# A change to a kernel

A Trainium2 kernel in raw Bass. Each change is traced through the code before it is run; then its result is given, and at the end why.

## The inputs

From the reference program:

~~~python
D_MODEL = 1024
BATCH = 1
SEQ = 256
DEPTH = 2
N_META = 16
CONV_GROUPS = 8
CONV_GROUP_DIM = 64
D_CONV = CONV_GROUPS * CONV_GROUP_DIM
CONV_WIDTH = 3
MLA_HEADS = 8
QK_NOPE = 64
QK_ROPE = 32
V_HEAD = 64
Q_LORA = 256
KV_LORA = 128
D_MLA = MLA_HEADS * V_HEAD
ROPE_BASE = 10000.0
Q_BLOCK = 128
NEG_INF = -1e30
D_FF = 2816
N_BRANCH = 2
ALPHA = (2 * DEPTH) ** 0.25
BETA = (8 * DEPTH) ** -0.25
LN_EPS = 1e-5
RMS_EPS = 1e-6
IN_SPLITS = (D_CONV, D_CONV, D_CONV, Q_LORA, KV_LORA, QK_ROPE, D_MODEL, D_MODEL)
D_IN = sum(IN_SPLITS)
CHUNK = 64
N_BRANCH_2 = 3
POOL_GROUPS = 4
POOL_GW = 128
POOL_W = POOL_GROUPS * POOL_GW
POOL_WINDOWS = (2, 4, 8, 16)
ML_HEADS = 4
ML_DH = 128
ML_W = ML_HEADS * ML_DH
CONV_W = 4
FOX_HEADS = 8
FOX_DH = 64
FOX_W = FOX_HEADS * FOX_DH
N_EXPERTS = 8
TOP_K = 2
D_FF_EXPERT = 3584
MOE_BLOCK = 128
NORM_EPS = 1e-6
IN_SIZES = (POOL_W, ML_W, ML_W, ML_W, ML_W, ML_HEADS, ML_HEADS, FOX_W, FOX_W, FOX_W, FOX_HEADS, N_BRANCH_2 * D_MODEL)
def setup_inputs(seed=0):
    out = dict(first_inputs(seed))
    for name, value in second_inputs(seed + 1).items():
        if name != "x":
            out[name + "_2"] = value
    return out
def setup_inputs(seed=0):
    import zlib
    import numpy as np
    out = dict(_drawn_inputs(seed))
    spreads = {}
    factors = {'mix_b_gate': 8.0,
     'q_norm_g': 8.0,
     'kv_norm_g': 6.786,
     'ml_b_i_2': 64.0,
     'moe_b_router_2': 3.671}
    for name, (base, spread) in spreads.items():
        noise = np.random.default_rng([zlib.crc32(name.encode()), seed]).standard_normal(out[name].shape)
        drawn = base * np.exp(spread * noise) if base else spread * noise
        out[name] = __import__('jax').numpy.asarray(drawn.astype(out[name].dtype))
    for name, factor in factors.items():
        out[name] = (out[name] * factor).astype(out[name].dtype)
    return out
~~~

## The kernel

This version passes the check below. Parts that the changes do not touch are left out, as marked.

~~~python
from contextlib import ExitStack
import numpy as np
import concourse.bass as bass
from concourse import mybir
F32 = mybir.dt.float32
F16 = mybir.dt.float16
BF16 = mybir.dt.bfloat16
U32 = mybir.dt.uint32
I32 = mybir.dt.int32
ALU = mybir.AluOpType
ACT = mybir.ActivationFunctionType
AX = mybir.AxisListType
P = 128
D = 1024
KC = D // P
SEQ = 256
META = 16
T1 = SEQ + META
T2 = SEQ
DEPTH = 2
# ... lines 21 to 23 left out
EC = FFE // P
# ... lines 25 to 33 left out
WS = 64.0
UNW = 1.0 / WS
SLOTS = 4
AHEAD = 2
TOGETHER = 5
# ... lines 39 to 42 left out
UNIT = 16 * P
# ... lines 44 to 57 left out
        self.first, self.units, self.size, self.base, self.after, self.gates = first, units, size, base, after, gates
# ... lines 59 to 62 left out
    for name, units, size, who, outputs, up in rows:
# ... lines 64 to 96 left out
S1, L_UNITS, L_VEC, L_ACT, L_GATES = schedule(ROWS1, 0, 0, 0, 0, [UNIT, UNIT])
S20, g_, v_, a_, s_ = schedule(MIX2 + DENSE2, DEPTH * L_UNITS, DEPTH * L_VEC, DEPTH * L_ACT, DEPTH * L_GATES, [UNIT, UNIT])
V_LAYER1 = v_
# ... lines 100 to 107 left out
C1 = {"ln_g": 0, "ln_b": 24, "gate_b": 48, "conv": 64, "q_g": 76, "kv_g": 78}
N1 = 79
C2 = {"mix_g": 0, "pool_s": 8, "conv": 12, "ml_g": 44, "ffn_g": 48}
N2 = 56
# ... lines 112 to 126 left out
def over_units(eng, phase, quads, body, loop=True):
# ... lines 128 to 136 left out
def over_units_ahead(eng, phase, quads, split, take, loop=True):
# ... lines 138 to 151 left out
    for u in range(trips * SLOTS, phase.units):
        late = u + AHEAD - phase.units
# ... lines 154 to 163 left out
def allocate(nc, ctx):
# ... lines 165 to 173 left out
    k.x_hi = sb("x_hi", [P, KC, T1], F16)
    k.x_lo = sb("x_lo", [P, KC, T1], F16)
    k.sq = sb("sq", [P, KC, T1], F32)
    ff = sb("ff", [P, EC * T2], F32)
    k.a_hi1 = ff[:, 0:FC * T1 // 2].bitcast(F16).rearrange("p (c t) -> p c t", t=T1)
    k.a_lo1 = ff[:, FC * T1 // 2:FC * T1].bitcast(F16).rearrange("p (c t) -> p c t", t=T1)
    k.a_hi2 = ff[:, 0:EC * T2 // 2].bitcast(F16).rearrange("p (c t) -> p c t", t=T2)
    k.a_lo2 = ff[:, EC * T2 // 2:EC * T2].bitcast(F16).rearrange("p (c t) -> p c t", t=T2)
    k.a_hi3 = ff[:, 0:EC * P // 2].bitcast(F16).rearrange("p (c t) -> p c t", t=P)
    k.a_lo3 = ff[:, EC * P // 2:EC * P].bitcast(F16).rearrange("p (c t) -> p c t", t=P)
    n = HEADS1 * T1
# ... lines 185 to 190 stand in the diff
    k.mix1 = mix[:, 0:32 * T1].rearrange("p (c t) -> p c t", t=T1)
    k.vt1 = mix[:, 32 * T1:32 * T1 + 3 * 512].rearrange("p (b n) -> p b n", n=512)
# ... lines 193 to 216 left out
    k.prod = sb("prod", [P, 2, T1], F32)
    k.merged = k.sq[:, 0:2, :]
    k.tmp = sb("tmp", [P, 3, T1], F32)
# ... lines 220 to 241 left out
    k.std = k.sq[:, 6:8, :]
    k.rstd = sb("rstd", [P, 2, T1], F32)
# ... lines 244 to 248 left out
    k.bias = sb("bias", [P, 2, 12], F32)
# ... lines 250 to 260 left out
    k.gates = sb("gates", [P, 2, EXPERTS], F32)
# ... lines 262 to 271 left out
    k.col = sb("col", [P, N1], F32)
    k.rows2 = sb("rows2", [N2, DEPTH, P], F32)
    k.col2 = sb("col2", [P, DEPTH, N2], F32)
    k.pscale = sb("pscale", [P, DEPTH, 4], F32)
    k.ident = sb("ident", [P, P], F32)
    k.tri = sb("tri", [P, P], F32)
    k.mask = sb("mask", [P, 3 * P], F32)
    k.mean_w = sb("mean_w", [P, P], F32)
# ... lines 280 to 292 left out
    k.eps = sb("eps", [P, 3], F32)
    k.warm = sb("warm", [P, 1], F32)
    k.ps = ctx.enter_context(nc.psum_tensor("ps", [P, 8, 512], F32))
# ... lines 296 to 300 left out
    k.unit_done = sem("unit_done")
    k.vec_evac = sem("vec_evac")
    k.act_evac = sem("act_evac")
# ... lines 304 to 313 left out
    k.h_ready = sem("h_ready")
    k.first_summed = sem("first_summed")
    k.squares_summed = sem("squares_summed")
    k.rest_summed = sem("rest_summed")
    k.wo_half = sem("wo_half")
    k.wo_half_out = sem("wo_half_out")
# ... lines 320 to 322 left out
    k.ln_scaled = sem("ln_scaled")
    k.rms_scaled = sem("rms_scaled")
    k.x_hi_ready = sem("x_hi_ready")
    k.x_ready = sem("x_ready")
# ... lines 327 to 377 left out
    k.rms_squared = sem("rms_squared")
    k.rms_mean = sem("rms_mean")
    k.rms_std = sem("rms_std")
# ... lines 381 to 407 left out
    k.rows2_loaded = sem("rows2_loaded")
    k.cols2_turned = sem("cols2_turned")
    k.cols2_ready = sem("cols2_ready")
# ... lines 411 to 417 left out
def sp_program(sp, k, i, out):
    def slot(g, q, shape_a, src_a, shape_b=None, src_b=None):
# ... lines 420 to 422 left out
        lo = 0
# ... lines 424 to 429 left out
    def up(phase, q, w_gate, w_up, gate0, up0):
        def unit(trip, j, g, q):
            u = (trip * SLOTS + j) * P
            slot(g, q, (KC, P), chunks(w_gate, 0, KC, u + gate0, P), (KC, P), chunks(w_up, 0, KC, u + up0, P))
        over_units(sp, phase, q, unit)
    def down(phase, q, w, fc):
        half, part = fc // 2, fc // 4
# ... lines 437 to 443 left out
    def wide(phase, q, w, col):
        def unit(trip, j, g, q):
            c = col(trip, j)
            slot(g, q, (KC // 2, 256), chunks(w, 0, KC // 2, c, 256), (KC // 2, 256), chunks(w, KC // 2, KC // 2, c, 256))
        over_units(sp, phase, q, unit)
# ... lines 449 to 523 left out
    sp.wait_ge(k.merged_ready, 2 * DEPTH * KC)
# ... lines 525 to 529 left out
def act_program(act, k, i, out):
    def split(g, q, size):
        s = g % SLOTS
        act.wait_ge(k.loaded[s], (q + g // SLOTS) * 32 + 32)
        if size == 12 * P:
            layer = 0 if g < S21["values"].first else 1
            first = (S20, S21)[layer]["branch"].first
            act.wait_ge(k.fox_loaded[s], (q + (g - first) // SLOTS + 2 * layer) * 16 + 16)
        act.wait_ge(k.unit_done, q * SLOTS + (g + 1))
        act.activation(k.w_hi[:, s, 0:size], k.w32[:, s, 0:size], ACT.Copy, scale=WS).then_inc(k.hi_ready, 1)
    def unit_used(g, q):
        act.wait_ge(k.unit_done, q * SLOTS + (g + 1 + SLOTS))
    def up(phase, q, vec0, gates0, t, ahead=0, b0=None):
        def take_at(base):
            def take(trip, j, g, q):
                o = trip * SLOTS + j
                unit_used(g, q)
                act.wait_ge(k.vec_evac, vec0 + o + (base + 1))
                act.activation(k.silu[:, j % 2, 0:t], k.ps[:, 2 * (j % 2), 0:t], ACT.Silu, scale=UNW).then_inc(k.silu_ready, 1)
# ... lines 549 to 555 stand in the diff
    def ahead_only(phase, q):
        over_units_ahead(act, phase, q, split, lambda trip, j, g, q: None)
    def root_ready():
        act.activation(k.warm[:, :], k.eps[:, 0:1], ACT.Sqrt)
    def square(c):
        act.activation(k.sq[:, c, :], k.h[:, c, :], ACT.Square).then_inc(k.ln_squared, 1)
# ... lines 562 to 565 left out
    def down_norm(n, phase, q, vec0, between=None):
        def take(trip, j, g, q):
            u = trip * SLOTS + j
            if u == SHIFT_STEP and between is not None:
                between()
            if u == SHIFT_STEP + 1:
                early_squares(n)
            if u > SHIFT_STEP and u % 2 == 1:
                c = u // 2
                if c == KC - 1:
                    root_ready()
                act.wait_ge(k.vec_evac, vec0 + phase.base + 2 + c + 1)
                square(c)
        over_units_ahead(act, phase, q, split, take, loop=False)
    def wo_norm(n, l, q, vec0):
        phase = S1["wo"]
# ... lines 582 to 584 left out
        act.wait_ge(k.vec_evac, vec0 + phase.base + 2 + 3)
        square(4)
        square(5)
        act.wait_ge(k.wo_half_out, l + 1)
# ... lines 589 to 618 stand in the diff
            act.activation(k.x_hi[:, m, 0:t], k.prod[:, m % 2, 0:t], ACT.Copy, scale=0.5 * UNW)
            if m >= 2:
                act.wait_ge(k.merged_ready, done0 + m - 1)
            act.activation(k.merged[:, m % 2, 0:t], k.prod[:, m % 2, 0:t], ACT.Copy, scale=0.5 * UNW).then_inc(k.merged_hi, 1)
        for m in range(KC):
            late = m + AHEAD - KC
# ... lines 625 to 631 left out
    def softmax_norm(b, queries, keys, pr=k.pr):
        act.activation(pr[0:queries, b, 0:keys], pr[0:queries, b, 0:keys], ACT.Copy, scale=k.stat[0:queries, b, 2:3]).then_inc(k.probs_ready, 1)
# ... lines 634 to 639 left out
    for c in range(KC):
        act.wait_ge(k.turned, c + 1)
        act.activation(k.h[:, c, :], k.ps[:, 4 + c % 4, 0:T1], ACT.Copy).then_inc(k.turned_out, 1)
    act.drain()
    act.sem_inc(k.h_ready, 1)
    split(1, 0, UNIT)
    for l in range(DEPTH):
        q, vec0, act0, gates0 = l * (L_UNITS // SLOTS), l * L_VEC, l * L_ACT, l * L_GATES
        act.wait_ge(k.vec_turned, l + 1)
        for name, src, n in (("ln_g", i["ln_g"][l].rearrange("i (c p) -> (i c) p", p=P), 24),
                             ("ln_b", i["ln_b"][l].rearrange("i (c p) -> (i c) p", p=P), 24),
                             ("gate_b", i["mix_b_gate"][l].rearrange("i (c p) -> (i c) p", p=P), 16),
                             ("conv", i["conv_w"][l].rearrange("i (c p) -> (i c) p", p=P), 12),
# ... lines 653 to 659 stand in the diff
            act.activation(k.col[:, :], k.ps[:, 6, 0:N1], ACT.Copy).then_inc(k.vec_ready, 1)
            act.drain()
        down_norm(l * 3, S1["down1"], q, vec0, take_vectors)
        layer_norm(l * 3, C1["ln_b"], q, S1["win"].first)
        def take_columns(u, b):
            act.activation(k.mix1[:, 2 * u:2 * u + 2, :], k.ps[:, b:b + 2, 0:T1], ACT.Copy, scale=UNW).then_inc(k.act_evac, 1)
        win, mid, side = S1["win"], S1["mid"], S1["side"]
        for u in range(win.units):
            late = u + AHEAD - win.units
            if u == 2:
                residual(C1["ln_b"])
            if u >= 2:
                split(win.first + u + AHEAD, q, win.size if late < 0 else win.after[late])
            if u == LAT_SQUARED:
                act.drain()
                act.activation(k.sq[:, 0:3, :], k.mix1[:, 12:15, :], ACT.Square).then_inc(k.lat_squared, 1)
            if u == LAT_ROOT:
                act.wait_ge(k.lat_mean, l + 1)
                act.activation(k.std[:, 0, :], k.ps[:, 4, 0:T1], ACT.Sqrt, bias=k.eps[:, 1:2], scale=float(D) / 256)
                act.activation(k.std[:, 1, :], k.ps[:, 5, 0:T1], ACT.Sqrt, bias=k.eps[:, 1:2], scale=float(D) / 128).then_inc(k.lat_std, 1)
            if u == LAT_HI:
                act.wait_ge(k.lat_normed, l + 1)
                act.activation(k.y_hi[:, 2, 0:3, :], k.sq[:, 3:6, :], ACT.Copy).then_inc(k.lat_hi, 1)
# ... lines 683 to 760 left out
        pair_high(3)
        take_side(8, 1)
        merge(S1["branch"], q, l * KC, T1)
# ... lines 764 to 794 stand in the diff
        def take_small(trip, j, g, q):
            unit_used(g, q)
            act.activation(k.gp[:, :, :], k.ps[:, 0:2, 0:16], ACT.Copy, scale=UNW).then_inc(k.act_evac, 1)
        over_units_ahead(act, s["small"], 0, split, take_small)
        def take_values(trip, j, g, q):
            if j == 0:
# ... lines 801 to 805 left out
                act.activation(k.ge[:, :, :], k.gl[:, :, :], ACT.Ln, bias=1.0).then_inc(k.gate_ln, 1)
# ... lines 807 to 900 left out
        act.activation(k.y_hi[:, 1, :, 0:T2], k.sq[:, 0:4, 0:T2], ACT.Copy).then_inc(k.ml_hi, 1)
        split(s["branch"].first + 1, 0, 12 * P)
        take_gated(12)
# ... lines 904 to 915 stand in the diff
        act.wait_ge(k.e_loaded[s], q * (16 * E_UNITS // E_SLOTS) + (16 * (u // E_SLOTS) + 16))
        act.wait_ge(k.unit_done, q * E_UNITS + (E_FIRST + SLOTS + u + 1 - E_SLOTS))
        act.activation(k.e_hi[s], k.e_w32[s], ACT.Copy, scale=WS).then_inc(k.hi_ready, 1)
    act.activation(k.warm[:, :], k.eps[:, 0:1], ACT.Exp)
    act.wait_ge(k.unit_done, E_FIRST + SLOTS)
# ... lines 921 to 925 left out
    act.activation(k.xt_hi[:, :, :], k.ps[:, 0:4, :].rearrange("p (b c) n -> p b (c n)", b=2), ACT.Copy).then_inc(k.xt_hi_ready, 1)
    def take_gathered(n):
        act.wait_ge(k.hi_gathered, n + 1)
        act.activation(k.x_hi[:, :, 0:P], k.ps[:, 0:2, :].rearrange("p b (c s) -> p (b c) s", s=P), ACT.Copy).then_inc(k.xe_hi_ready, 1)
    def expert(r, e, last):
        q = e + r * EXPERTS
        def take(u):
            b = u // 4 % 2
            if u < UP_UNITS and u % 4 == 1:
                act.wait_ge(k.unit_done, q * E_UNITS + (E_FIRST + SLOTS + u + 1))
                act.wait_ge(k.vec_evac, q * BLOCKS + (E_VEC + 2 + u // 4 - 1))
                act.activation(k.e_silu[:, b, :], k.ps[:, 2 * b, :], ACT.Silu, scale=UNW).then_inc(k.silu_ready, 1)
            if u == UP_UNITS:
                act.activation(k.gate_now[:, :], k.slot_gate[:, bass.ds(e, 1)], ACT.Copy)
            if u == HI_TAKEN and not last:
                take_gathered(q + 1)
            if u == E_UNITS - 1:
                act.wait_ge(k.unit_done, q * E_UNITS + (E_FIRST + SLOTS + E_UNITS))
                act.wait_ge(k.sum_added_to, e + (r * (EXPERTS + 1) + 1))
                act.activation(k.d_hi, k.ps[:, 2:4, :].rearrange("p b n -> p (b n)"), ACT.Copy, scale=k.gate_now[:, 0:1]).then_inc(k.down_hi_ready, 1)
# ... lines 946 to 970 left out
def vec_program(vec, k, i, out):
    def split(g, q, size):
        s = g % SLOTS
        vec.wait_ge(k.hi_ready, q * SLOTS + (g + 1))
        vec.scalar_tensor_tensor(k.w_lo[:, s, 0:size], k.w32[:, s, 0:size], WS, k.w_hi[:, s, 0:size],
                                 ALU.mult, ALU.subtract).then_inc(k.parts_ready, 1)
    def unit_used(g, q):
        vec.wait_ge(k.unit_done, q * SLOTS + (g + 1 + SLOTS))
    def ahead_only(phase, q):
        over_units_ahead(vec, phase, q, split, lambda trip, j, g, q: None)
    def up(phase, q, gates0, t, factor):
        def take(trip, j, g, q):
            o, b = trip * SLOTS + j, j % 2
            vec.wait_ge(k.silu_ready, gates0 + o + (phase.gates + 1))
            vec.wait_ge(k.ff_ready, gates0 + o + (phase.gates + 1))
            vec.scalar_tensor_tensor(k.prod[:, b, 0:t], k.silu[:, b, 0:t], factor * UNW, k.ps[:, 2 * b + 1, 0:t],
                                     ALU.mult, ALU.mult).then_inc(k.vec_evac, 1)
        over_units_ahead(vec, phase, q, split, take)
    def down(phase, q, add):
        def take(trip, j, g, q):
            if (j % 2) == 1:
                unit_used(g, q)
                add(trip * 2 + j // 2, k.ps[:, 2 * (j // 2), :])
# ... lines 994 to 1006 left out
    def down_norm(n, phase, q):
        def take(trip, j, g, q):
# ... lines 1009 to 1024 left out
        over_units_ahead(vec, phase, q, split, take, loop=False)
    def wo_norm(n, q):
        phase = S1["wo"]
# ... lines 1028 to 1047 left out
        vec.wait_ge(k.wo_half, n // 3 + 1)
        vec.tensor_tensor(k.h[:, 6, :], k.h[:, 6, :], k.ps[:, 2, 0:T1], ALU.add).then_inc(k.wo_half_out, 1)
        split(g + 5, q, UNIT)
        unit_used(g + 3, q)
        vec.tensor_tensor(k.h[:, 7, :], k.h[:, 7, :], k.ps[:, 3, 0:T1], ALU.add).then_inc(k.vec_evac, 1)
    def add_plain(m, acc):
        x = k.h[:, bass.ds(m, 1), META:T1]
        vec.scalar_tensor_tensor(x, acc[:, 0:T2].unsqueeze(1), UNW, x, ALU.mult, ALU.add).then_inc(k.vec_evac, 1)
    def scaled(c, t, lo, x_hi0):
        if c < KC:
            t(c)
# ... lines 1059 to 1065 stand in the diff
        vec.wait_ge(k.rest_squared, n + 1)
        vec.wait_ge(k.ln_var, n + 1)
        vec.tensor_tensor(k.tmp[:, 1, :], k.ps[:, 5, 0:T1], k.tmp[:, 1, :], ALU.subtract).then_inc(k.ln_spread, 1)
        u(0)
        vec.wait_ge(k.ln_std, n + 1)
        vec.reciprocal(k.rstd[:, 0, :], k.std[:, 0, :])
        vec.drain()
        def t(c):
            vec.scalar_tensor_tensor(k.sq[:, c, :], k.h[:, c, :], k.col[:, g0 + c:g0 + c + 1], k.rstd[:, 0, :],
                                     ALU.mult, ALU.mult).then_inc(k.ln_scaled, 1)
            if c + 1 < KC:
# ... lines 1077 to 1088 stand in the diff
                                     ALU.mult, ALU.mult).then_inc(k.rms_scaled, 1)
# ... lines 1090 to 1096 stand in the diff
    def softmax_norm(bank, b, queries, keys):
        vec.reciprocal(k.stat[0:queries, b, 2:3], k.stat[0:queries, b, 1:2]).then_inc(k.sum_inverted, 1)
    def mla_mask(h, j, bank, b, first, queries, keys):
        vec.scalar_tensor_tensor(k.sc[0:queries, b, 0:keys], k.ps[0:queries, 4 + bank, 0:keys], QK ** -0.5,
                                 k.mask[0:queries, 256 - first:256 - first + keys], ALU.mult, ALU.add)
# ... lines 1102 to 1107 left out
    vec.memset(k.eps[:, 2:3], 4.0 * RMS_EPS).then_inc(k.consts_set, 1)
    vec.sem_inc(k.parts_ready, SLOTS)
    vec.sem_inc(k.unit_done, SLOTS)
# ... lines 1111 to 1119 left out
    for l in range(DEPTH):
        q, gates0 = l * (L_UNITS // SLOTS), l * L_GATES
# ... lines 1122 to 1190 left out
        vec.wait_ge(k.act_evac, l * L_ACT + (side.base + 18 + 2))
        def take_branch(trip, j, g, q):
# ... lines 1193 to 1196 left out
            vec.scalar_tensor_tensor(k.tmp[:, 1, :], k.mix1[:, m + 24, :], 1.0, k.ps[:, b + 1, 0:T1], ALU.add, ALU.mult).then_inc(k.vec_evac, 1)
# ... lines 1198 to 1200 left out
            vec.tensor_tensor(k.prod[:, m % 2, :], k.tmp[:, 0, :], k.tmp[:, 1, :], ALU.add).then_inc(k.branches_summed, 1)
        over_units_ahead(vec, S1["branch"], q, split, take_branch, loop=False)
        wo_norm(l * 3 + 1, q)
# ... lines 1204 to 1218 stand in the diff
            for lag in range(4):
                w = k.col2[:, l, C2["conv"] + 8 * (3 - lag) + c:C2["conv"] + 8 * (3 - lag) + c + 1]
# ... lines 1221 to 1229 left out
        vec.wait_ge(k.act_evac, s["small"].base + 1 + 2)
        vec.tensor_tensor(k.gx[:, :, :], k.gp[:, :, :], k.gbias[:, l, :].unsqueeze(1).broadcast_to([P, 2, 16]), ALU.add).then_inc(k.small_ready, 1)
# ... lines 1232 to 1340 left out
        vec.wait_ge(k.act_evac, rest.base + 8 + 2)
        def take_branch2(trip, j, g, q):
# ... lines 1343 to 1348 left out
            a.then_inc(k.vec_evac, 1)
            vec.drain()
            vec.tensor_tensor(k.tmp[:, 0, 0:T2], k.tmp[:, 0, 0:T2], k.tmp[:, 1, 0:T2], ALU.add)
            vec.drain()
            if m >= 2:
# ... lines 1354 to 1371 stand in the diff
            down(s["down"], 0, add_plain)
    def expert_split(u, q):
# ... lines 1374 to 1410 left out
        first = SPREAD[r]
# ... lines 1412 to 1438 left out
    def expert(r, e, last):
        q = e + r * EXPERTS
        def take(u):
            b = u // 4 % 2
            if u < UP_UNITS and u % 4 == 3:
                vec.wait_ge(k.unit_done, q * E_UNITS + (E_FIRST + SLOTS + u + 1))
                vec.wait_ge(k.silu_ready, q * BLOCKS + (E_GATES + u // 4 + 1))
                vec.wait_ge(k.ff_ready, q * BLOCKS + (E_GATES + u // 4 + 1))
                vec.scalar_tensor_tensor(k.e_prod[:, b, :], k.e_silu[:, b, :], UNW, k.ps[:, 2 * b + 1, :],
                                         ALU.mult, ALU.mult).then_inc(k.vec_evac, 1)
            if u == LO_TAKEN and not last:
                take_gathered(q + 1)
            if u == E_UNITS - 1:
                vec.wait_ge(k.down_hi_ready, q + 1)
                vec.scalar_tensor_tensor(k.d_lo, k.ps[:, 2:4, :].rearrange("p b n -> p (b n)"), k.slot_gate[:, bass.ds(e, 1)], k.d_hi,
                                         ALU.mult, ALU.subtract).then_inc(k.down_ready, 1)
# ... lines 1455 to 1479 left out
def pool_program(pool, k, i, out):
    def up(phase, vec0, t, a_hi, a_lo, beside=None):
        def take(trip, j, g, q):
            o, b = trip * SLOTS + j, j % 2
            pool.wait_ge(k.vec_evac, vec0 + o + (phase.base + 2 + 1))
            pool.sem_inc(k.pool_steps, 1)
            pool.tensor_copy(a_hi[:, bass.ds(o, 1), :], k.prod[:, b:b + 1, 0:t])
            pool.drain()
            pool.tensor_tensor(a_lo[:, bass.ds(o, 1), :], k.prod[:, b:b + 1, 0:t], a_hi[:, bass.ds(o, 1), :], ALU.subtract).then_inc(k.ff_ready, 1)
            if beside is not None:
                beside(o)
        over_units(pool, phase, 0, take, loop=beside is None)
    ss, rest = k.prod[:, 0, :], k.prod[:, 1, :]
# ... lines 1493 to 1497 left out
    def down_norm(n):
        add_squares(n, 1, EARLY)
        pool.wait_ge(k.ln_squared, n * KC + 6)
        pool.tensor_tensor(rest, k.h[:, 4, :], k.h[:, 5, :], ALU.add)
        add_squares(n, 4, 6)
        pool.wait_ge(k.ln_squared, n * KC + 7)
        pool.tensor_tensor(rest, rest, k.h[:, 6, :], ALU.add).then_inc(k.rest_summed, 1)
        pool.tensor_tensor(ss, ss, k.sq[:, 6, :], ALU.add).then_inc(k.squares_summed, 1)
    def wo_norm(n, vec0):
        add_squares(n, 1, EARLY)
        pool.sem_inc(k.squares_summed, 1)
        pool.wait_ge(k.vec_evac, vec0 + S1["wo"].base + 2 + 3)
        pool.tensor_tensor(rest, k.h[:, 4, :], k.h[:, 5, :], ALU.add)
# ... lines 1511 to 1516 stand in the diff
            pool.tensor_tensor(k.x_lo[:, m, 0:t], k.merged[:, m % 2, 0:t], k.x_hi[:, m, 0:t], ALU.subtract).then_inc(k.merged_ready, 1)
# ... lines 1518 to 1572 left out
    for l in range(DEPTH):
# ... lines 1574 to 1599 left out
        for n in range(4):
            src = (k.pb, k.pa)[n % 2]
# ... lines 1602 to 1609 stand in the diff
            prod = k.e_prod[:, b, :].rearrange("p (c s) -> p c s", s=P)
            pool.wait_ge(k.vec_evac, q * BLOCKS + (E_VEC + 2 + block + 1))
            pool.sem_inc(k.pool_steps, 1)
            pool.tensor_copy(k.a_hi3[:, rows, :], prod)
            pool.drain()
            pool.tensor_tensor(k.a_lo3[:, rows, :], prod, k.a_hi3[:, rows, :], ALU.subtract).then_inc(k.ff_ready, 1)
# ... lines 1616 to 1623 left out
def pe_program(pe, k, i, out):
    def parts(acc, w_hi, w_lo, x_hi, x_lo, first, last):
        pe.matmul(acc, w_hi, x_hi, start=first, stop=False)
        pe.matmul(acc, w_hi, x_lo, start=False, stop=False)
        return pe.matmul(acc, w_lo, x_hi, start=False, stop=last)
    def chain(acc, s, tiles, x_hi, x_lo, first=True, last=True):
        for n, (c, m, kc) in enumerate(tiles):
            a = parts(acc, k.w_hi[:, s, c:c + m], k.w_lo[:, s, c:c + m], x_hi[:, kc, :], x_lo[:, kc, :],
                      first and n == 0, last and n == len(tiles) - 1)
        return a
    def stand_alone():
        pe.sem_inc(k.pe_steps, 1)
    def weights(g, q):
        pe.wait_ge(k.parts_ready, q * SLOTS + (g + 1 + SLOTS))
# ... lines 1638 to 1640 left out
    def opening(phase, q, evac, evac0, x_hi, x_lo, t, chunk, n_step, kc_step, late=False, both=TOGETHER):
# ... lines 1642 to 1660 left out
        for kc in range(together):
# ... lines 1662 to 1689 left out
    def normed(ready):
        return (lambda kc: pe.wait_ge(k.x_hi_ready, ready + (kc + 1))), (lambda kc: pe.wait_ge(k.x_ready, ready + (kc + 1)))
    def merged(ready):
        return (lambda kc: pe.wait_ge(k.merged_hi, ready + (kc + 1))), (lambda kc: pe.wait_ge(k.merged_ready, ready + (kc + 1)))
    def up(phase, q, vec0, x_hi, x_lo, t, chunk, late=False):
        opening(phase, q, k.vec_evac, vec0, x_hi, x_lo, t, chunk, D, P, late, TOGETHER_LN if t == T1 else TOGETHER)
        phase = behind_opening(phase)
        def unit(trip, j, g, q):
            s, b = g % SLOTS, 2 * (j % 2)
            weights(g, q)
            pe.wait_ge(k.vec_evac, vec0 + (trip * SLOTS + j) + (phase.base + 1))
            for n in range(2):
                a = chain(k.ps[:, b + n, 0:t], s, [(n * D + kc * P, P, kc) for kc in range(KC)], x_hi, x_lo)
            a.then_inc(k.unit_done, 1)
        over_units(pe, phase, q, unit)
    def down(phase, q, vec0, gates, a_hi, a_lo, t, fc, behind=None):
        half = fc // 2
# ... lines 1707 to 1716 left out
        over_units(pe, phase, q, unit, loop=behind is None)
    def wide(phase, q, evac, evac0, x_hi, x_lo, t, chunk=None, behind=None, late=False, turn=0):
        before = 0
        if chunk is not None:
            opening(phase, q, evac, evac0, x_hi, x_lo, t, chunk, P, 256, late, TOGETHER_LN if t == T1 else TOGETHER)
            phase, before = behind_opening(phase), 2
        def unit(trip, j, g, q):
            s, b = g % SLOTS, 2 * ((j + turn) % 2)
            weights(g, q)
            pe.wait_ge(evac, evac0 + (trip * SLOTS + j) + (phase.base + 1))
            for n in range(2):
                a = chain(k.ps[:, b + n, 0:t], s, [(kc * 256 + n * P, P, kc) for kc in range(KC)], x_hi, x_lo)
            a.then_inc(k.unit_done, 1)
            if behind is not None:
                behind(before + trip * SLOTS + j)
        over_units(pe, phase, q, unit, loop=behind is None)
    def add_mean(x, first=False, last=False):
        return pe.matmul(k.ps[:, 4, 0:T1], k.mean_w[:, :], x, start=first, stop=last)
    def add_var(x, first=False, last=False):
# ... lines 1736 to 1741 left out
    def keep_warm():
        for _ in range(KEEP_WARM):
            pe.matmul(k.ps[:, 7, 0:P], k.mean_w[:, :], k.mean_w[:, :], start=True, stop=True)
    def down_norm(n, phase, vec0):
# ... lines 1746 to 1759 left out
    def wo_norm(n, q, vec0, chunk):
        phase = S1["wo"]
        opening(phase, q, k.vec_evac, vec0, k.x_hi, k.x_lo, T1, chunk, P, 256, True)
        for u in (2, 3):
# ... lines 1764 to 1766 left out
            for half in range(2):
# ... lines 1768 to 1770 left out
                if (u, half) == (3, 0):
                    a.then_inc(k.wo_half, 1)
                    pe.wait_ge(k.squares_summed, n + 1)
                    add_var(k.prod[:, 0, :], first=True)
            a.then_inc(k.unit_done, 1)
# ... lines 1776 to 1779 left out
        pe.wait_ge(k.vec_evac, vec0 + phase.base + 2 + 4)
        add_mean(k.h[:, 7, :], last=True).then_inc(k.ln_rest, 1)
        for c in (5, 6, 7):
            squared(n, c)
# ... lines 1784 to 1794 stand in the diff
    pe.wait_ge(k.tokens_loaded, 48)
    for c in range(KC):
# ... lines 1797 to 1801 left out
    for l in range(DEPTH):
        q, vec0, act0, gates0 = l * (L_UNITS // SLOTS), l * L_VEC, l * L_ACT, l * L_GATES
# ... lines 1804 to 1806 left out
        pe.transpose(k.ps[:, 6, 0:N1], k.rows[:, :], k.ident[0:N1, 0:N1]).then_inc(k.vec_turned, 1)
# ... lines 1808 to 1820 left out
        x_hi, x_lo = k.y_hi[:, 2], k.y_lo[:, 2]
# ... lines 1822 to 1858 left out
        for b, (first, n, _) in enumerate(QB1):
# ... lines 1860 to 1920 left out
        def branch(trip, j, g, q):
            s, b = g % SLOTS, 2 * ((j + 1) % 2)
            weights(g, q)
            pe.wait_ge(k.vec_evac, vec0 + (trip * SLOTS + j) + (S1["branch"].base + 1))
            if trip == 0 and j == 1:
                pe.wait_ge(k.act_evac, act0 + (side.base + 18 + 2))
            for n in range(2):
                if trip == 0 and j == 0 and n == 1:
                    pe.wait_ge(k.y_ready, l * 4 + 4)
                a = chain(k.ps[:, b + n, 0:T1], s, [(n * 512 + c * P, P, c) for c in range(4)], k.y_hi[:, n], k.y_lo[:, n])
            a.then_inc(k.unit_done, 1)
# ... lines 1932 to 1948 stand in the diff
            pe.matmul(acc, k.x_hi[:, kc, tok], k.w_hi[:, st, c:c + n], start=first, stop=False)
            pe.matmul(acc, k.x_lo[:, kc, tok], k.w_hi[:, st, c:c + n], start=False, stop=False)
            return pe.matmul(acc, k.x_hi[:, kc, tok], k.w_lo[:, st, c:c + n], start=False, stop=last)
        g = s["small"].first
        weights(g, 0)
        pe.wait_ge(k.act_evac, s["small"].base + 1)
# ... lines 1955 to 1958 left out
        a.then_inc(k.unit_done, 1)
# ... lines 1960 to 2003 left out
        for half in range(2):
# ... lines 2005 to 2009 left out
        for half in range(2):
# ... lines 2011 to 2086 left out
        for half in range(2):
            gated_half(12, half)
        sum_values(11)
        for half in range(2):
# ... lines 2091 to 2094 left out
        def branch2(trip, j, g, q):
            st, b = g % SLOTS, 2 * (j % 2)
            weights(g, q)
            pe.wait_ge(k.vec_evac, (trip * SLOTS + j) + (s["branch"].base + 1))
            for n in range(3):
# ... lines 2100 to 2103 left out
                if trip == 0 and j == 1 and n == 0:
                    pe.wait_ge(k.act_evac, rest.base + 8 + 2)
                a = chain(k.ps[:, b + n // 2, 256 * (n % 2):256 * (n % 2) + 256], st, [(n * 512 + c * P, P, c) for c in range(4)],
# ... lines 2107 to 2116 stand in the diff
        for t in range(2):
            a = pe.matmul(k.ps[:, 6 + t, 0:EXPERTS], k.sq[:, c, t * P:(t + 1) * P], k.wr[:, c, :], start=c == 0, stop=c == KC - 1)
# ... lines 2119 to 2159 left out
    def expert(r, e, last):
        q = e + r * EXPERTS
        added = e + (r * (EXPERTS + 1) + 1)
        half = KC // 2
# ... lines 2164 to 2182 left out
        for d in range(DOWN_UNITS):
# ... lines 2184 to 2190 left out
            for c in range(2):
                ff = 2 * d + c
# ... lines 2193 to 2261 left out
    half = ROPE // 2
# ... lines 2263 to 2295 left out
~~~

## The check

Each version is built for the chip and then run in the instruction-level simulator with its race detector on. The run must end, and the outputs must be finite and agree with the reference within bounds. A version can fail by a data race, a semaphore race, a deadlock, NaN or inf, wrong values, a read of memory that it has not written, or a refusal by the build. The simulator fills memory that was never written with NaN and refuses most reads of bytes that still belong to an earlier tile.

## Change 1, to the kernel above

~~~diff
--- before.py
+++ after.py
@@ -185,6 +185,7 @@
     k.qf = ff[:, 0:n].rearrange("p (h t) -> p h t", t=T1)
     k.kf = ff[:, n:2 * n].rearrange("p (h t) -> p h t", t=T1)
     k.rope_a = ff[:, 2 * n:3 * n].rearrange("p (h t) -> p h t", t=T1)
+    k.sq2 = ff[:, 0:KC * T2].rearrange("p (c t) -> p c t", t=T2)
     k.qkc = ff[:, 0:8 * T2].rearrange("p (c t) -> p c t", t=T2)
     k.vtok = ff[:, 8 * T2:16 * T2].rearrange("p (t n) -> p t n", n=4 * T2)
     mix = sb("mix", [P, 48 * T2], F32)
@@ -549,7 +550,7 @@
             return take
         for u in range(ahead):
             take_at(phase.base)(0, u, phase.first + u, q)
-        if ahead:
+        if b0 is not None:
             residual(b0)
         phase = Phase(phase.first + ahead, phase.units - ahead, phase.size, phase.base + ahead, phase.after, 0)
         over_units_ahead(act, phase, q, split, take_at(phase.base))
@@ -589,30 +590,55 @@
         square(6)
         act.wait_ge(k.vec_evac, vec0 + phase.base + 2 + 4)
         square(7)
-    def layer_norm(n, b0, q, following):
+    def layer_norm(n, b0, q, following, last=False):
         act.wait_ge(k.ln_rest, n + 1)
         act.activation(k.tmp[:, 1, :], k.ps[:, 4, 0:T1], ACT.Square).then_inc(k.rest_squared, 1)
         act.wait_ge(k.ln_spread, n + 1)
         act.activation(k.std[:, 0, :], k.tmp[:, 1, :], ACT.Sqrt, bias=k.eps[:, 0:1]).then_inc(k.ln_std, 1)
+        split(following + 2, q, UNIT)
+        if last:
+            for c in range(KC):
+                act.wait_ge(k.ln_scaled, n * KC + (c + 1))
+                act.activation(k.sq2[:, c, :], k.sq[:, c, META:T1], ACT.Square, bias=k.col[:, b0 + c:b0 + c + 1]).then_inc(k.rms_squared, 1)
+            return
         for c in range(KC):
             act.wait_ge(k.ln_scaled, n * KC + (c + 1))
             act.activation(k.x_hi[:, c, :], k.sq[:, c, :], ACT.Identity, bias=k.col[:, b0 + c:b0 + c + 1]).then_inc(k.x_hi_ready, 1)
-        split(following + 2, q, UNIT)
         split(following + 3, q, UNIT)
     def residual(b0):
         for c in range(KC):
             a = act.activation(k.h[:, c, :], k.sq[:, c, :], ACT.Identity, bias=k.col[:, b0 + c:b0 + c + 1])
         a.then_inc(k.h_ready, 1)
-    def rms_norm(n, to_parts=True):
+    def rms_square(c):
+        act.activation(k.sq[:, c, 0:T2], k.h[:, c, META:T1], ACT.Square).then_inc(k.rms_squared, 1)
+    def wout_squares(phase, l):
+        ahead_only(phase, 0)
         root_ready()
         for c in range(KC):
-            act.activation(k.sq[:, c, 0:T2], k.h[:, c, META:T1], ACT.Square).then_inc(k.rms_squared, 1)
+            if c == 6:
+                act.wait_ge(k.wo_half_out, DEPTH + l + 1)
+            else:
+                act.wait_ge(k.vec_evac, phase.base + 2 + c // 2 + 1)
+            rms_square(c)
+    def down_squares(phase):
+        def take(trip, j, g, q):
+            u = trip * SLOTS + j
+            if u % 2 == 1:
+                if u == 2 * KC - 1:
+                    root_ready()
+                act.wait_ge(k.vec_evac, phase.base + 2 + u // 2 + 1)
+                rms_square(u // 2)
+        over_units_ahead(act, phase, 0, split, take, loop=False)
+    def rms_norm(n, following):
         act.wait_ge(k.rms_mean, n + 1)
-        act.activation(k.std[:, 0, 0:T2], k.ps[:, 4, 0:T2], ACT.Sqrt, bias=k.eps[:, 1:2]).then_inc(k.rms_std, 1)
-        if to_parts:
+        act.activation(k.tmp[:, 0, 0:T2], k.ps[:, 4, 0:T2], ACT.Sqrt, bias=k.eps[:, 1:2]).then_inc(k.rms_std, 1)
+        if following is not None:
+            if n:
+                split(following.first + 2, 0, UNIT)
             for c in range(KC):
                 act.wait_ge(k.rms_scaled, n * KC + c + 1)
                 act.activation(k.x_hi[:, c, 0:T2], k.sq[:, c, 0:T2], ACT.Copy).then_inc(k.x_hi_ready, 1)
+            split(following.first + 3, 0, UNIT)
     def merge(phase, q, done0, t):
         def take(m):
             act.wait_ge(k.branches_summed, done0 + m + 1)
@@ -653,7 +679,7 @@
                              ("q_g", i["q_norm_g"][l].rearrange("(c p) -> c p", p=P), 2),
                              ("kv_g", i["kv_norm_g"][l].rearrange("(c p) -> c p", p=P), 1)):
             act.dma_start(k.rows[C1[name]:C1[name] + n, :], src).then_inc(k.vec_loaded, 16)
-        up(S1["up1"], q, vec0, gates0 + S1["up1"].gates, T1, ahead=2 if l else 0, b0=C1["ln_b"] + 2 * KC)
+        up(S1["up1"], q, vec0, gates0 + S1["up1"].gates, T1, ahead=2 if l else 0, b0=C1["ln_b"] + 2 * KC if l else None)
         def take_vectors():
             act.wait_ge(k.vec_turned, l + 2)
             act.activation(k.gate_b[:, :], k.ps[:, 6, C1["gate_b"]:C1["gate_b"] + 16], ACT.Copy, scale=0.5)
@@ -764,31 +790,25 @@
         wo_norm(l * 3 + 1, l, q, vec0)
         layer_norm(l * 3 + 1, C1["ln_b"] + KC, q, S1["up2"].first)
         up(S1["up2"], q, vec0, gates0 + S1["up2"].gates, T1, ahead=2, b0=C1["ln_b"] + KC)
-        down_norm(l * 3 + 2, S1["down2"], q, vec0)
-        layer_norm(l * 3 + 2, C1["ln_b"] + 2 * KC, q, L_UNITS)
-        if l == DEPTH - 1:
-            residual(C1["ln_b"] + 2 * KC)
-    act.wait_ge(k.cols2_turned, 1)
-    for l in range(DEPTH):
-        cp = act.activation(k.col2[:, l, :], k.ps[:, 6, l * N2:(l + 1) * N2], ACT.Copy)
-    cp.then_inc(k.cols2_ready, 1)
+        def take_columns2():
+            act.wait_ge(k.cols2_turned, 1)
+            for n in range(DEPTH):
+                cp = act.activation(k.col2[:, n, :], k.ps[:, 6, n * N2:(n + 1) * N2], ACT.Copy)
+            cp.then_inc(k.cols2_ready, 1)
+        last = l == DEPTH - 1
+        down_norm(l * 3 + 2, S1["down2"], q, vec0, take_columns2 if last else None)
+        layer_norm(l * 3 + 2, C1["ln_b"] + 2 * KC, q, L_UNITS, last)
     for l in range(DEPTH):
         s = S20 if l == 0 else S21
-        if l == 0:
-            act.drain()
-            act.wait_ge(k.x_ready, (3 * DEPTH + 1) * KC)
-        else:
-            act.wait_ge(k.vec_evac, V_LAYER1 + 2)
-        rms_norm(2 * l)
+        rms_norm(2 * l, s["ml_qk"])
         def take_pairs(c0, turn=0):
             def take(trip, j, g, q):
                 unit_used(g, q)
                 b = 2 * ((j + turn) % 2)
                 act.activation(k.mix2[:, c0 + 2 * j:c0 + 2 * j + 2, :], k.ps[:, b:b + 2, 0:T2], ACT.Copy, scale=UNW).then_inc(k.act_evac, 1)
             return take
-        split_here = s["ml_qk"].first + (4 if l == 0 else 2)
         def split_rest(g, q, size):
-            if g >= split_here:
+            if g >= s["ml_qk"].first + 4:
                 split(g, q, size)
         over_units_ahead(act, s["ml_qk"], 0, split_rest, take_pairs(4))
         over_units_ahead(act, s["fox_qk"], 0, split, take_pairs(12))
@@ -904,12 +924,11 @@
         fox_high(3)
         take_gated(13)
         merge(s["branch"], 0, (DEPTH + l) * KC, T2)
-        ahead_only(s["wout"], 0)
-        act.wait_ge(k.vec_evac, s["wout"].base + 4 + 2)
-        rms_norm(2 * l + 1, to_parts=l == 0)
+        wout_squares(s["wout"], l)
+        rms_norm(2 * l + 1, s["up"] if l == 0 else None)
         if l == 0:
-            up(s["up"], 0, 0, s["up"].gates, T2)
-            ahead_only(s["down"], 0)
+            up(s["up"], 0, 0, s["up"].gates, T2, ahead=2)
+            down_squares(s["down"])
     act.dma_start(k.final_g, i["final_norm_g_2"].rearrange("(a n) -> a n", a=1).broadcast_to([P, D])).then_inc(k.final_g_loaded, 16)
     def expert_split(u, q):
         s = u % E_SLOTS
@@ -1059,7 +1078,7 @@
         if lo and c > 0:
             vec.wait_ge(k.x_hi_ready, x_hi0 + c)
             lo(c - 1).then_inc(k.x_ready, 1)
-    def layer_norm(n, g0, b0):
+    def layer_norm(n, g0, b0, last=False):
         rest = k.ps[:, 4, 0:T1]
         def u(c):
             vec.tensor_tensor(k.h[:, c, :], k.h[:, c, :], rest, ALU.subtract)
@@ -1077,12 +1096,20 @@
                 u(c + 1)
         def lo(c):
             return vec.scalar_tensor_tensor(k.x_lo[:, c, :], k.sq[:, c, :], k.col[:, b0 + c:b0 + c + 1], k.x_hi[:, c, :], ALU.add, ALU.subtract)
+        def plain(c):
+            vec.tensor_scalar(k.h[:, c, META:T1], k.sq[:, c, META:T1], k.col[:, b0 + c:b0 + c + 1], None, ALU.add)
         for c in range(KC + 1):
-            scaled(c, t, lo, (n + 1) * KC)
+            if last:
+                if c < KC:
+                    t(c)
+                if c > 0:
+                    plain(c - 1)
+            else:
+                scaled(c, t, lo, (n + 1) * KC)
             vec.drain()
     def rms_norm(n, l, g0, to_parts=True):
         vec.wait_ge(k.rms_std, n + 1)
-        vec.reciprocal(k.rstd[:, 0, 0:T2], k.std[:, 0, 0:T2])
+        vec.reciprocal(k.rstd[:, 0, 0:T2], k.tmp[:, 0, 0:T2])
         vec.drain()
         def t(c):
             vec.scalar_tensor_tensor(k.sq[:, c, 0:T2], k.h[:, c, META:T1], k.col2[:, l, g0 + c:g0 + c + 1], k.rstd[:, 0, 0:T2],
@@ -1090,7 +1117,7 @@
         def lo(c):
             return vec.tensor_tensor(k.x_lo[:, c, 0:T2], k.sq[:, c, 0:T2], k.x_hi[:, c, 0:T2], ALU.subtract)
         for c in range(KC + 1):
-            scaled(c, t, lo if to_parts else None, (3 * DEPTH + n + 1) * KC)
+            scaled(c, t, lo if to_parts else None, (3 * DEPTH + n) * KC)
     def softmax_max(b, queries, keys, sc=k.sc):
         vec.drain()
         vec.tensor_reduce(k.stat[0:queries, b, 0:1], sc[0:queries, b, 0:keys], AX.X, ALU.max, negate=True).then_inc(k.masked, 1)
@@ -1204,15 +1231,15 @@
         layer_norm(l * 3 + 1, C1["ln_g"] + KC, C1["ln_b"] + KC)
         up(S1["up2"], q, gates0, T1, 0.5)
         down_norm(l * 3 + 2, S1["down2"], q)
-        layer_norm(l * 3 + 2, C1["ln_g"] + 2 * KC, C1["ln_b"] + 2 * KC)
+        layer_norm(l * 3 + 2, C1["ln_g"] + 2 * KC, C1["ln_b"] + 2 * KC, last=l == DEPTH - 1)
     for l in range(DEPTH):
         s = S20 if l == 0 else S21
         vec.drain()
         if l == 0:
             vec.wait_ge(k.cols2_ready, 1)
+        rms_norm(2 * l, l, C2["mix_g"])
+        if l == 0:
             vec.tensor_scalar(k.pscale[:, :, :], k.col2[:, :, C2["pool_s"]:C2["pool_s"] + 4], UNW, None, ALU.mult).then_inc(k.consts_set, 1)
-            vec.wait_ge(k.h_ready, 3 * DEPTH + 1)
-        rms_norm(2 * l, l, C2["mix_g"])
         ahead_only(s["ml_qk"], 0)
         def conv(c):
             vec.wait_ge(k.act_evac, s["ml_qk"].base + c // 2 + 1 + 2)
@@ -1354,18 +1381,32 @@
                 vec.wait_ge(k.merged_hi, (DEPTH + l) * KC + m - 1)
             vec.tensor_tensor(k.prod[:, m % 2, 0:T2], k.tmp[:, 0, 0:T2], k.tmp[:, 2, 0:T2], ALU.add).then_inc(k.branches_summed, 1)
         over_units_ahead(vec, s["branch"], 0, split, take_branch2, loop=False)
-        def take_wout(trip, j, g, q):
-            c, b = (trip * SLOTS + j) * 2, 2 * (j % 2)
-            unit_used(g, q)
-            x = k.h[:, bass.ds(c, 2), META:T1]
+        wout = s["wout"]
+        g = wout.first
+        def add_chunks(u):
+            unit_used(g + u, 0)
+            x, b = k.h[:, 2 * u:2 * u + 2, META:T1], 2 * (u % 2)
             vec.scalar_tensor_tensor(x, k.ps[:, b:b + 2, 0:T2], UNW, x, ALU.mult, ALU.add).then_inc(k.vec_evac, 1)
-        over_units_ahead(vec, s["wout"], 0, split, take_wout)
-        vec.drain()
-        if l == 1:
+        split(g + 2, 0, UNIT)
+        split(g + 3, 0, UNIT)
+        add_chunks(0)
+        add_chunks(1)
+        if l == 0:
+            split(g + 4, 0, UNIT)
+        else:
             vec.memset(k.to_token[:, 0, :], 0.0)
             vec.memset(k.d_hi, 0.0)
             vec.memset(k.d_lo, 0.0).then_inc(k.down_ready, 1)
             vec.memset(k.zeros, 0.0).then_inc(k.zeros_set, 1)
+        add_chunks(2)
+        x = k.h[:, 6:8, META:T1]
+        vec.wait_ge(k.wo_half, DEPTH + l + 1)
+        vec.scalar_tensor_tensor(x[:, 0, :], k.ps[:, 2, 0:T2], UNW, x[:, 0, :], ALU.mult, ALU.add).then_inc(k.wo_half_out, 1)
+        if l == 0:
+            split(g + 5, 0, UNIT)
+        unit_used(g + 3, 0)
+        vec.scalar_tensor_tensor(x[:, 1, :], k.ps[:, 3, 0:T2], UNW, x[:, 1, :], ALU.mult, ALU.add).then_inc(k.vec_evac, 1)
+        vec.drain()
         rms_norm(2 * l + 1, l, C2["ffn_g"], to_parts=l == 0)
         if l == 0:
             up(s["up"], 0, 0, T2, 1.0)
@@ -1511,6 +1552,12 @@
         pool.drain()
         pool.wait_ge(k.wo_half_out, n // 3 + 1)
         pool.tensor_tensor(rest, rest, k.h[:, 6, :], ALU.add).then_inc(k.rest_summed, 1)
+    def add_rms(n, last):
+        for c in range(1, last):
+            pool.wait_ge(k.rms_squared, n * KC + (c + 1))
+            pool.tensor_tensor(ss[:, 0:T2], k.sq[:, 0, 0:T2] if c == 1 else ss[:, 0:T2], k.sq[:, c, 0:T2], ALU.add)
+            pool.drain()
+        pool.sem_inc(k.squares_summed, 1)
     def merge(done0, t):
         for m in range(KC):
             pool.wait_ge(k.merged_hi, done0 + m + 1)
@@ -1602,8 +1649,10 @@
             a = pool.tensor_tensor(k.y_lo[:, 0, n, 0:T2], src[:, n, z:z + T2], k.y_hi[:, 0, n, 0:T2], ALU.subtract)
         a.then_inc(k.pool_ready, 1)
         merge((DEPTH + l) * KC, T2)
+        add_rms(2 * l + 1, 6)
         if l == 0:
             up(s["up"], 0, T2, k.a_hi2, k.a_lo2)
+            add_rms(2, 7)
     def expert(q):
         for block in range(BLOCKS):
             b, rows = block % 2, slice(block * BLOCK_CHUNKS, (block + 1) * BLOCK_CHUNKS)
@@ -1784,11 +1833,28 @@
             a = add_var(k.sq[:, c, :], last=c == 7)
         a.then_inc(k.ln_var, 1)
         keep_warm()
-    def rms_norm(n):
-        for c in range(KC):
+    def rms_sum(x, first=False, last=False):
+        return pe.matmul(k.ps[:, 4, 0:T2], k.mean_w[:, :], x, start=first, stop=last)
+    def rms_norm(n, summed):
+        pe.wait_ge(k.squares_summed, 3 * DEPTH + n)
+        rms_sum(k.prod[:, 0, 0:T2], first=True)
+        for c in range(summed, KC):
             pe.wait_ge(k.rms_squared, n * KC + c + 1)
-            a = pe.matmul(k.ps[:, 4, 0:T2], k.mean_w[:, :], k.sq[:, c, 0:T2], start=c == 0, stop=c == KC - 1)
+            a = rms_sum(k.sq[:, c, 0:T2], last=c == KC - 1)
         a.then_inc(k.rms_mean, 1)
+        keep_warm()
+    def wout_norm(n, l, phase, x_hi, x_lo, chunk):
+        opening(phase, 0, k.vec_evac, 0, x_hi, x_lo, T2, chunk, P, 256, True)
+        for u in (2, 3):
+            g = phase.first + u
+            weights(g, 0)
+            pe.wait_ge(k.vec_evac, u + (phase.base + 1))
+            for half in range(2):
+                a = chain(k.ps[:, 2 * (u % 2) + half, 0:T2], g % SLOTS, [(kc * 256 + half * P, P, kc) for kc in range(KC)], x_hi, x_lo)
+                if (u, half) == (3, 0):
+                    a.then_inc(k.wo_half, 1)
+            a.then_inc(k.unit_done, 1)
+        rms_norm(n, 6)
     pe.wait_ge(k.consts_set, 1)
     for _ in range(WARM_UP):
         pe.matmul(k.ps[:, 0, 0:P], k.mean_w[:, :], k.mean_w[:, :], start=True, stop=True)
@@ -1932,17 +1998,24 @@
         over_units(pe, S1["branch"], q, branch, loop=False)
         wo_norm(l * 3 + 1, q, vec0, merged(l * KC))
         up(S1["up2"], q, vec0, k.x_hi, k.x_lo, T1, normed(l * (3 * KC) + 2 * KC))
+        if l == DEPTH - 1:
+            pe.wait_ge(k.rows2_loaded, 16 * 6)
+            for n in range(DEPTH):
+                a = pe.transpose(k.ps[:, 6, n * N2:(n + 1) * N2], k.rows2[:, n, :], k.ident[0:N2, 0:N2])
+            a.then_inc(k.cols2_turned, 1)
         down(S1["down2"], q, vec0, gates0 + FC, k.a_hi1, k.a_lo1, T1, FC, down_norm(l * 3 + 2, S1["down2"], vec0))
-    pe.wait_ge(k.rows2_loaded, 16 * 6)
-    for l in range(DEPTH):
-        a = pe.transpose(k.ps[:, 6, l * N2:(l + 1) * N2], k.rows2[:, l, :], k.ident[0:N2, 0:N2])
-    a.then_inc(k.cols2_turned, 1)
+    for c in range(KC):
+        pe.wait_ge(k.rms_squared, c + 1)
+        a = rms_sum(k.sq2[:, c, :], first=c == 0, last=c == KC - 1)
+    a.then_inc(k.rms_mean, 1)
+    keep_warm()
     x_hi, x_lo = k.x_hi[:, :, 0:T2], k.x_lo[:, :, 0:T2]
     for l in range(DEPTH):
         s = S20 if l == 0 else S21
-        rms_norm(2 * l)
+        if l:
+            rms_norm(2 * l, 7)
         all_out((DEPTH * L_VEC if l == 0 else V_LAYER1) + 2, s["ml_qk"].base + 2)
-        wide(s["ml_qk"], 0, k.act_evac, 0, x_hi, x_lo, T2, normed((3 * DEPTH + 2 * l + 1) * KC))
+        wide(s["ml_qk"], 0, k.act_evac, 0, x_hi, x_lo, T2, normed((3 * DEPTH + 2 * l) * KC))
         wide(s["fox_qk"], 0, k.act_evac, 0, x_hi, x_lo, T2)
         def parts_turned(acc, st, c, n, kc, t, first, last):
             tok = slice(t * P, (t + 1) * P)
@@ -2107,10 +2180,9 @@
                           k.y_hi[:, n, :, 0:T2], k.y_lo[:, n, :, 0:T2])
             a.then_inc(k.unit_done, 1)
         over_units(pe, s["branch"], 0, branch2, loop=False)
-        wide(s["wout"], 0, k.vec_evac, 0, x_hi, x_lo, T2, merged((DEPTH + l) * KC), late=True)
-        rms_norm(2 * l + 1)
+        wout_norm(2 * l + 1, l, s["wout"], x_hi, x_lo, merged((DEPTH + l) * KC))
         if l == 0:
-            up(s["up"], 0, 0, x_hi, x_lo, T2, normed((3 * DEPTH + 2 * l + 2) * KC))
+            up(s["up"], 0, 0, x_hi, x_lo, T2, normed((3 * DEPTH + 2 * l + 1) * KC))
             down(s["down"], 0, 0, s["up"].gates, k.a_hi2, k.a_lo2, T2, FC)
     for c in range(KC):
         pe.wait_ge(k.rms_scaled, (2 * DEPTH - 1) * KC + c + 1)
~~~

### Trace

1. Hunks in order.
- allocate: adds `k.sq2`, a view of `ff[:, 0:2048]`.
- ACT `up`: `residual` now depends on `b0`.
- ACT `layer_norm`: a `last` form writes sq2 and raises `rms_squared`; split +2 moves earlier.
- ACT rms: `wout_squares` and `down_squares` added; the root goes to `tmp[:, 0]`; splits +2 and +3 move in.
- ACT main: col2 copies from bank 6 move into down2; waits on `x_ready` and `V_LAYER1 + 2` are removed; `up` gets ahead=2.
- Vector `layer_norm`: `last` writes h directly with `plain`. `rms_norm` bases drop by KC. The `h_ready` wait is removed and pscale moves later.
- Vector wout: unrolled, using `wo_half` and `wo_half_out`; memsets move earlier.
- Pool: `add_rms` sums into `prod[:, 0]` and raises `squares_summed`.
- PE: new `rms_sum` in bank 4, `rms_norm(n, summed)`, `wout_norm`, earlier col2 transposes, and a loop over sq2 after the layers.

2. Bytes of sq2. FC is 22, so `a_hi1` covers ff words 0 to 2992 and sq2 covers 0 to 2048. Can ACT overwrite `a_hi1` while down2 still reads it? ACT first waits `act.wait_ge(k.ln_rest, n + 1)`, which PE raises after the down chains, and then waits `ln_scaled`. The matmuls are finished by then. The next tenant, `qkc`, belongs to the mixer after `rms_mean`, so this view is clean.

3. Count of `rms_squared`. The last layer norm gives 1..8, `wout_squares` for l=0 gives 9..16, `down_squares` 17..24, and `wout_squares` for l=1 25..32. PE waits c+1 for the first, and `n * KC + c + 1` with n=1, 2, 3 later. Pool waits `n * KC + (c + 1)`. They agree.

4. Count of `squares_summed`. Phase one gives 6, one per norm. `add_rms(1)` makes 7, `add_rms(2)` 8, `add_rms(3)` 9. PE waits `3 * DEPTH + n` = 7, 8, 9. The increment follows `pool.drain()`. Matched.

5. Bases of `x_hi_ready` and `x_ready`. The last layer norm (n=5) no longer raises either, so five norms plus the opening set give 48. The first RMS norm raises 49..56. PE waits `(3 * DEPTH + 0) * KC` + kc + 1 = 49 at first; Vector's `x_hi0` is 48. For l=0, n=1 the base is 56 on both sides; for l=1, n=2 it is 64. Consistent.

6. The first RMS sum in PSUM. PE now runs, straight after the layer loop:
`pe.wait_ge(k.rms_squared, c + 1)` then `rms_sum(k.sq2[:, c, :], first=c == 0, ...)`, whose output is `k.ps[:, 4, 0:T2]`. Who still uses bank 4? Vector's `layer_norm` has `rest = k.ps[:, 4, 0:T1]`, and `u(c)` subtracts it from `h[:, c]`. By hand with n=5: Vector runs u(0), the reciprocal, then t(0), which writes `sq[:, 0]` and raises `ln_scaled` to 41. Still inside t(0) comes `u(c + 1)`, that is u(1), which reads bank 4. t(1) then runs u(2), and so on until t(6) runs u(7).

7. The other side of that moment. ACT's last branch waits `ln_scaled` ≥ 41 and squares chunk 0 into sq2, raising `rms_squared` to 1. PE's c=0 wait is met, and its matmul with `first=True` overwrites bank 4, columns 0..255. Does any wait put u(1) to u(7) before it? `ln_scaled` 41 is attached to the t(0) product, issued ahead of u(1), so it says nothing about u(1), and less about u(7).

8. Could an earlier PE wait cover it? After `ln_var`, PE only does `keep_warm()` on bank 7 and leaves the loop. `ln_var` itself precedes Vector's u(0). The loop has no wait on a Vector semaphore. Waiting for the last chunk, `rms_squared` ≥ 8, would cover u(7), since it needs `ln_scaled` 48, but that wait stands at c=7, after seven matmuls into the bank. At a middle trip, c=3 needs `ln_scaled` 44, so u(4) to u(7) remain unordered.

9. Consequence. The PSUM page of the Trainium skill says two engines on one bank and quadrant at once collide, TensorE write against VectorE read included. Here the addresses overlap as well, and later u(c) would subtract a partial sum of squares instead of the mean. The former order was safe: the squares were taken from h after `x_ready` and `h_ready`. The new early sum lost that.

10. Remaining places: ACT's root to `tmp[:, 0, 0:T2]`. Previously std lay in `sq[:, 6:8]`. In the sq2 form sq chunks 6 and 7 may still be read by `plain`, so tmp avoids them. Vector reads `k.tmp[:, 0, 0:T2]` after `rms_std`. The same name on both sides closes it.

11. wout. vec_evac rises once each for add_chunks 0, 1, 2 and once for the last half, four in all, as before. ACT waits base+2+1, +2, +3 for c = 0..5, `wo_half_out` DEPTH+l+1 for c=6, and base+2+4 for c=7. Phase one raised `wo_half_out` twice, so 3 and 4 are right; `wo_half` likewise. Does writing `sq[:, 0:2]` hit `merged`? Pool's last merge read raises `merged_ready`, PE needs it before unit 0 finishes, and vec_evac follows. That chain orders it.

12. Pool's `ss` is `prod[:, 0]`. ACT read prod in merge before its squares, and `rms_squared` ≥ n*KC+2 follows those reads. PE's read ends before `rms_mean`, then `rms_std`, then Vector's next prod write. Closed.

13. down_squares. At u=1 ACT waits for chunk 0, which needs down units 0 and 1, whose high parts were split ahead. At u=15 it waits for evacuation 8. This is the lag that `down_norm` uses, so no cycle appears. For the early memsets of `to_token`, `d_hi` and `d_lo`, the allocations are left out and nothing is concluded.

14. Weighing. The counts and the split order hold up in the printed lines. The bank 4 overwrite against u(1) to u(7) is unordered on every schedule, with all deciding lines printed, and is met before any output could be compared. The forecast is a data race on PSUM bank 4 between PE's first `rms_sum` and Vector's mean subtraction; wrong values would be only its consequence.

Verdict before the run: it fails with a data race (chance of passing: 4 in 100).

### Result

The version failed with a data race.

~~~text
PsumBankConflict: PSUM bank conflict (core 0): PE WRITE(ps) and the earlier DVE READ(ps) both use PSUM bank 4, partitions 0-31, and nothing orders them: the earlier instruction is DVE instruction #791 and engine PE is only synchronized with DVE instructions through #788.
Prior Instruction I-7221 : DVE TensorTensor out=[dt.float32@h_set+544:[[2176, 128], [1, 272]]] in=[dt.float32@h_set+544:[[2176, 128], [1, 272]], dt.float32@ps_set+2048:[[4096, 128], [1, 272]]] op=AluOpType.subtract 
Current Instruction I-17286 :  PE Matmult wait:S[rms_squared]>=1 out=[dt.float32@ps_set+2048:[[4096, 128], [1, 256]]] in=[dt.float32@ff_set:[[7168, 128], [1, 256]], dt.float32@mean_w_set:[[128, 128], [1, 128]]] start_tensor_calc=True stop_tensor_calc=False tile_size=(128, 128) tile_position=(0, 0) 
~~~

## Trying a fix

Steps 6 to 8 found this: I-17286 is `rms_sum` at c=0, and I-7221, DVE #791, is u(2), since 544 = 2 * 272. The repair needs a bank already released; bank 5 is, after `ln_spread`, and keeps the overlap that a longer wait would lose.

~~~diff
--- before.py
+++ after.py
@@ -632,5 +632,5 @@
     def rms_norm(n, following):
         act.wait_ge(k.rms_mean, n + 1)
-        act.activation(k.tmp[:, 0, 0:T2], k.ps[:, 4, 0:T2], ACT.Sqrt, bias=k.eps[:, 1:2]).then_inc(k.rms_std, 1)
+        act.activation(k.tmp[:, 0, 0:T2], k.ps[:, 4 if n else 5, 0:T2], ACT.Sqrt, bias=k.eps[:, 1:2]).then_inc(k.rms_std, 1)
         if following is not None:
             if n:
@@ -1834,6 +1834,6 @@
         a.then_inc(k.ln_var, 1)
         keep_warm()
-    def rms_sum(x, first=False, last=False):
-        return pe.matmul(k.ps[:, 4, 0:T2], k.mean_w[:, :], x, start=first, stop=last)
+    def rms_sum(x, first=False, last=False, bank=4):
+        return pe.matmul(k.ps[:, bank, 0:T2], k.mean_w[:, :], x, start=first, stop=last)
     def rms_norm(n, summed):
         pe.wait_ge(k.squares_summed, 3 * DEPTH + n)
@@ -2007,5 +2007,5 @@
     for c in range(KC):
         pe.wait_ge(k.rms_squared, c + 1)
-        a = rms_sum(k.sq2[:, c, :], first=c == 0, last=c == KC - 1)
+        a = rms_sum(k.sq2[:, c, :], first=c == 0, last=c == KC - 1, bank=5)
     a.then_inc(k.rms_mean, 1)
     keep_warm()
~~~

Vector's only printed read of bank 5 in the norm raises `ln_spread`; ACT waits for it before any `rms_squared`, so PE's write follows. ACT's root reads bank 5 only for n=0, and `x_hi_ready` orders PE's next users behind it. No count moves. The remaining risk is a second fault that this one hid, above all the earlier memsets of `to_token`, `d_hi` and `d_lo`, whose storage is left out. A pass is more likely than not. Chance of passing: 77 in 100.

The patched version passed the check.

The run confirms that bank 5 takes the first RMS sum without a conflict and that the values agree; the patched version was not run on a chip. This cures the fault: the write now goes to a bank whose last reader PE already follows. No wait is added and the early sum stays. The order behind `x_hi_ready` rests partly on `opening`, some of whose lines are left out.

## Why change 1 failed

The deciding rule is from the Trainium skill's PSUM page: a TensorE write and a VectorE read of one bank and quadrant need an order between them. Before the change, `act.wait_ge(k.x_ready, (3 * DEPTH + 1) * KC)` held ACT's squares, and so PE's first sum, behind every u(c). On a chip the collision raises an error, and a later u(c) could subtract sums of squares.

The trace in hindsight. The forecast was right. Steps 6 to 8 decided it, and they hold: 5 × 8 + 1 = 41, and the c=3 trip needs 44. Step 14 is false where it says "with all deciding lines printed": the body of PE's `down_norm`, on which step 8 rests for what PE does after `ln_var`, is left out. The message, which has PE synchronized only through DVE #788, bears out that no such line orders u(2). The patched version leaves the counts of steps 3 to 5, the `tmp` root of step 10 and the unrolled wout of step 11 as they were, and the whole passed. Step 11 rests partly on `opening`, of which lines are left out. Step 13 left the memset targets open; the run met no fault there, though their allocations remain unseen.

To carry over. When a sum in PSUM is started earlier, from per-chunk signals, check that every access by another engine to the bank and quadrants it writes is ordered against its matmuls: a signal attached to chunk c's product does not cover the subtraction issued after it.
